# A change to a kernel

A Trainium2 kernel in Tile for eight cores. Each change is traced through the code before it is run; then its result is given, and at the end why.

## The inputs

From the reference program:

~~~python
D_MODEL = 1024
BATCH = 1
SEQ = 512
DEPTH = 2
HEAD_DIM = 64
D_MIX = D_MODEL
DIFF_WIDTH = D_MIX // 2
DIFF_HEADS = DIFF_WIDTH // (2 * HEAD_DIM)
SWA_WIDTH = D_MIX - DIFF_WIDTH
SWA_HEADS = SWA_WIDTH // HEAD_DIM
SWA_KV_HEADS = 2
SWA_GROUP = SWA_HEADS // SWA_KV_HEADS
WINDOW = 128
BLOCK = 128
ROPE_THETA = 10000.0
D_FF = -(-8 * D_MODEL // (3 * 256)) * 256
EPS = 1e-6
NEG = -1e30
DQ_DIFF = DIFF_HEADS * 2 * HEAD_DIM
DK_DIFF = DIFF_HEADS * 2 * HEAD_DIM
DV_DIFF = DIFF_HEADS * 2 * HEAD_DIM
DQ_SWA = SWA_HEADS * HEAD_DIM
DK_SWA = SWA_KV_HEADS * HEAD_DIM
DV_SWA = SWA_KV_HEADS * HEAD_DIM
SPLITS = tuple(np.cumsum([DQ_DIFF, DK_DIFF, DV_DIFF, DQ_SWA, DK_SWA])[:].tolist())
D_IN_PROJ = DQ_DIFF + DK_DIFF + DV_DIFF + DQ_SWA + DK_SWA + DV_SWA
kernel_name = "hymba_diffattn_swa_sink_sandwich_adaln"
_drawn_inputs = setup_float32
def setup_float32(seed: int = 0) -> dict:
    key = jax.random.key(0)
    ks = jax.random.split(key, 20)
    f32 = jnp.float32
    nrm = lambda k, shape, s: jax.random.normal(k, shape, f32) * s
    gain = lambda k, shape: 1.0 + 0.02 * jax.random.normal(k, shape, f32)
    return {
        "x": nrm(ks[0], (BATCH, SEQ, D_MODEL), 1.0),
        "c": nrm(ks[1], (BATCH, D_MODEL), 1.0),
        "ada_w": nrm(ks[2], (DEPTH, D_MODEL, 6 * D_MODEL), 0.5 * D_MODEL ** -0.5),
        "ada_b": nrm(ks[3], (DEPTH, 6 * D_MODEL), 0.02),
        "g_mix_pre": gain(ks[4], (DEPTH, D_MODEL)),
        "g_mix_post": gain(ks[5], (DEPTH, D_MODEL)),
        "g_ffn_pre": gain(ks[6], (DEPTH, D_MODEL)),
        "g_ffn_post": gain(ks[7], (DEPTH, D_MODEL)),
        "w_in": nrm(ks[8], (DEPTH, D_MODEL, D_IN_PROJ), D_MODEL ** -0.5),
        "lambda_q1": nrm(ks[9], (DEPTH, HEAD_DIM), 0.1),
        "lambda_k1": nrm(ks[10], (DEPTH, HEAD_DIM), 0.1),
        "lambda_q2": nrm(ks[11], (DEPTH, HEAD_DIM), 0.1),
        "lambda_k2": nrm(ks[12], (DEPTH, HEAD_DIM), 0.1),
        "subln_g": gain(ks[13], (DEPTH, 2 * HEAD_DIM)),
        "sinks": nrm(ks[14], (DEPTH, SWA_HEADS), 0.5),
        "w_out": nrm(ks[15], (DEPTH, D_MIX, D_MODEL), D_MIX ** -0.5),
        "w_gate": nrm(ks[16], (DEPTH, D_MODEL, D_FF), D_MODEL ** -0.5),
        "w_up": nrm(ks[17], (DEPTH, D_MODEL, D_FF), D_MODEL ** -0.5),
        "w_down": nrm(ks[18], (DEPTH, D_FF, D_MODEL), D_FF ** -0.5),
    }
def setup_float32(seed=0):
    import zlib
    import numpy as np
    out = dict(_drawn_inputs(seed))
    spreads = {}
    factors = {'g_mix_pre': 6.206,
     'g_mix_post': 5.997,
     'g_ffn_pre': 5.162,
     'g_ffn_post': 6.918,
     'lambda_q1': 8.0,
     'lambda_k1': 3.756,
     'lambda_q2': 3.335,
     'lambda_k2': 2.902,
     'subln_g': 6.787,
     'sinks': 8.0}
    for name, (base, spread) in spreads.items():
        noise = np.random.default_rng([zlib.crc32(name.encode()), seed]).standard_normal(out[name].shape)
        drawn = base * np.exp(spread * noise) if base else spread * noise
        out[name] = __import__('jax').numpy.asarray(drawn.astype(out[name].dtype))
    for name, factor in factors.items():
        out[name] = (out[name] * factor).astype(out[name].dtype)
    return out
def setup_inputs():
    return {k: jnp.asarray(v).astype(jnp.bfloat16) for k, v in setup_float32(0).items()}
~~~

## The kernel

This version passes the check below. Parts that the changes do not touch are left out, as marked.

~~~python
import math
import ml_dtypes
import numpy as np
import concourse.bass as bass
import concourse.tile as tile
from concourse import mybir
BF = mybir.dt.bfloat16
F32 = mybir.dt.float32
F16 = mybir.dt.float16
AF = mybir.ActivationFunctionType
ALU = mybir.AluOpType
AX = mybir.AxisListType
ET = mybir.EngineType
ALL = ("core_a", "core_b", "hbm")
GROUPS = [list(range(8))]
L = 2
D = 1024
NEG = 1e30
# ... lines 19 to 27 left out
def _tables():
    bf = ml_dtypes.bfloat16
# ... lines 30 to 34 left out
    rope = np.zeros((8, 128, 4, 64), np.float32)
    for r in range(8):
        rows = 128 * np.arange(4)[:, None] + 16 * r + np.arange(16)[None, :]
        qrows = rows.reshape(4, 2, 8).transpose(1, 0, 2).reshape(-1)
        rows = rows.reshape(-1)
        rope[r, :, 0] = -0.125 * cos[qrows][:, d].T
        rope[r, :, 1] = -0.125 * sin[qrows][:, d].T
# ... lines 42 to 71 stand in the diff
        tc.sbuf_pool(name="act", bufs=1) as ap,
        tc.psum_pool(name="ps", bufs=8) as psp,
        tc.manual_schedule(engines={ET.SP, ET.Activation, ET.PE, ET.DVE, ET.Pool}),
    ):
        def psum(shape=(128, 512), dt=F32):
            return psp.tile(list(shape), dt, name="ps", tag="ps")
        def act(*a, **k):
            return nc.scalar.activation(*a, **k)
        cT = pp.tile([128, 1], BF, name="cT")
# ... lines 81 to 104 stand in the diff
        scr32 = pp.tile([1, 1], F32, name="scr32")
        def gate(src, dt=F16):
            nc.sync.dma_start(out=(scr16 if dt == F16 else scr32)[:], in_=src)
# ... lines 108 to 115 stand in the diff
        def load_wout(l):
# ... lines 117 to 127 stand in the diff
            nc.sync.dma_start(out=t[0:96, 2, :], in_=ins["w_down"][l, 256:352, :])
            wd[l] = t
# ... lines 130 to 137 stand in the diff
        nc.vector.memset(ones_e[:], 1.0 / 128)
        epst = pp.tile([128, 1], F32, name="epst")
        nc.vector.memset(epst[:], 1e-6)
# ... lines 141 to 144 left out
        def warm(n):
            ps = psum()
            for _ in range(n):
                nc.tensor.matmul(ps[:], lhsT=ones_d[:], rhs=junk[:], start=True, stop=True, skip_group_check=True)
# ... lines 149 to 168 left out
        class Mods:
            def __init__(self, l, t0, t1):
                self.l, self.t0, self.t1, self.n = l, t0, t1, t1 - t0
            def part(self):
                l, t0, t1, n = self.l, self.t0, self.t1, self.n
                ps = psum((128, n, 2))
                for t in range(t0, t1):
                    nc.tensor.matmul(
                        ps[:, t - t0, :], lhsT=ada[l][:, 128 * t : 128 * t + 128], rhs=cact[:],
                        start=True, stop=True, skip_group_check=True,
                    )
                self.p = pp.tile([128, n], F32, name=f"mpart{l}_{t0}")
                nc.vector.tensor_reduce(self.p[:], ps[:], axis=AX.X, op=ALU.add)
            def gather(self):
                self.all = pp.tile([128, 8, self.n], F32, name=f"mall{self.l}_{self.t0}")
                with tc.collective(replica_groups=GROUPS, shared_outs=[self.all[:]], sems=1) as cc:
                    inc = cc.remote_dma_broadcast_einops(
                        self.all[:], self.p[:], remote_sem=cc.sems[0], repeat="R p f -> S p R f"
                    )
                    cc.wait_inc(cc.sems[0], inc, acquire=[self.all[:]])
            def total(self):
                l, t0, t1 = self.l, self.t0, self.t1
                m = pp.tile([128, self.n], F32, name=f"mod{l}_{t0}")
# ... lines 192 to 198 stand in the diff
                nc.tensor.matmul(ss[:], lhsT=ones[:], rhs=sq[:, k * n : (k + 1) * n], start=(k == 0), stop=(k == nchunk - 1))
            ln = ap.tile([128, n], F32, name="ln", tag=f"ln{n}", bufs=2)
            act(ln[:], ss[:], AF.Ln, bias=epst[:])
            rs = ap.tile([128, n], F32, name="rs", tag=f"rs{n}", bufs=2)
            act(rs[:], ln[:], AF.Exp, scale=-0.5)
            return rs
        def bc(t, n=32):
            return t.unsqueeze(2).to_broadcast([128, 8, n])
        def bcr(t, n=32):
            return t[:, None, :].to_broadcast([128, 8, n])
        def scale_vec(name, sc, g, plus1):
            t = pp.tile([128, 8], F32, name=name)
            nc.vector.scalar_tensor_tensor(
                t[:], in0=sc, scalar=(1.0 if plus1 else 0.0), in1=g, op0=ALU.add, op1=ALU.mult
            )
            return t
        def big(shape, dt=F32):
            return ap.tile(shape, dt, name="big", tag="big", bufs=6)
# ... lines 217 to 219 left out
        for i, nm in enumerate(["lambda_q1", "lambda_k1", "lambda_q2", "lambda_k2"]):
# ... lines 221 to 224 left out
        for i in range(2):
            nc.gpsimd.dma_start(
                out=sinkv[64 * i : 64 * i + 64, :],
                in_=ins["sinks"][:, i : i + 1].rearrange("l o -> o l").to_broadcast([64, 2]),
            )
        for u in range(2):
# ... lines 231 to 236 stand in the diff
            nc.tensor.transpose(psx[:, k, :], xrow[:, 128 * k : 128 * k + 128], ident[0:64, 0:64])
# ... lines 238 to 244 stand in the diff
        vT = pp.tile([128, 162], F32, name="vT")
        nc.vector.tensor_copy(vT[:], psb[:, 0:162])
        bT = vT[:, 0:96]
        gT = [[vT[:, 96 + 16 * i + 8 * l : 96 + 16 * i + 8 * l + 8] for l in range(L)] for i in range(4)]
# ... lines 249 to 251 left out
        nc.vector.tensor_tensor(
            xr[:].rearrange("p k (f r) -> p f k r", f=2), xT[:],
            rs0[:].rearrange("p (f r) -> p f r", f=2).unsqueeze(2).to_broadcast([128, 2, 8, 32]), op=ALU.mult,
        )
        rot32 = pp.tile([128, 128], F32, name="rot32")
        nc.vector.tensor_copy(rot32[:], rot)
# ... lines 258 to 264 stand in the diff
            b4 = lambda t: t[:, ks].unsqueeze(2).to_broadcast([128, 4, 64])
            nc.vector.tensor_tensor(xr[:, ks], xr[:, ks], b4(A1), op=ALU.mult)
            nc.vector.tensor_tensor(xr[:, ks], xr[:, ks], b4(sh1), op=ALU.add)
            nc.scalar.copy(h[:, ks], xr[:, ks])
# ... lines 269 to 275 stand in the diff
        nc.vector.tensor_reduce(lsum[:], lprod[:].rearrange("p a l e -> p (a l) e"), axis=AX.X, op=ALU.add)
        lexp = pp.tile([128, 4], F32, name="lexp")
        act(lexp[:], lsum[:], AF.Exp)
        nc.vector.tensor_tensor(lv[64:128, :], lexp[64:128, 2:4], lexp[64:128, 0:2], op=ALU.subtract)
        gsubs = pp.tile([128, 2], F32, name="gsubs")
        nsink = pp.tile([128, 2], F32, name="nsink")
        nc.vector.tensor_scalar(nsink[:], sinkv[:], -1.0, None, op0=ALU.mult)
        for l in range(L):
# ... lines 284 to 296 stand in the diff
                    nc.tensor.matmul(Aq[:, t, :], lhsT=w_in[l][k][:, c0 : c0 + 128],
                                     rhs=hx[:, k, :].rearrange("p (j b t) -> p b j t", j=4, b=2),
                                     start=first and i == 0, stop=last and i == len(hs) - 1, skip_group_check=True)
            def k_mm(k, t, first, last):
                for i, hx in enumerate(hs):
                    st, sp = first and i == 0, last and i == len(hs) - 1
                    if t < 4:
                        c0 = 512 + 128 * t
# ... lines 305 to 325 stand in the diff
                return rp
            def rope_c(rp, n, i):
                b = big([128, 8, 64], MT)
                nc.vector.tensor_tensor(b[:, 0:n], rp[:], rb(rope[:, i + 1, :], n), op=ALU.mult)
                return b
            qst = ap.tile([128, 8, 2, 32], DT, name="qst", tag="qst")
            kst = ap.tile([128, 8, 2, 64], DT, name="kst", tag="kst")
# ... lines 333 to 393 stand in the diff
                        incs[i] = cc.remote_dma_broadcast_einops(qa[:], qst[:], remote_sem=cc.sems[0], rearrange="R p S u f -> S p R u f")
# ... lines 395 to 408 stand in the diff
                    (nc.vector.tensor_copy if i == 0 else nc.scalar.copy)(
# ... lines 410 to 422 stand in the diff
                    self.i0 = 0 if unit == 0 else max(0, j - 1)
                    self.nb = j + 1 - self.i0
                    self.nk = 128 * self.nb
# ... lines 426 to 431 left out
                def maxes(self):
                    nk = self.nk
                    self.nm = ap.tile([128, 1], F32, name="nm", bufs=8)
# ... lines 435 to 454 left out
                def transp(self):
                    self.nq = nq = 64 if self.unit == 0 else 128
                    self.PT = psum((128, self.nb, nq))
                    for b in range(self.nb):
                        nc.tensor.matmul(self.PT[:, b, :], lhsT=self.P[:, 128 * b : 128 * b + 128], rhs=self.dg[:, 0:nq], start=True, stop=True, skip_group_check=True)
                def evac(self):
                    pt = ap.tile([128, 256], F16, name="pt", bufs=3)
# ... lines 462 to 487 stand in the diff
                        oa[:].rearrange("p r u j t -> p r (u j t)"), ost[:].rearrange("p r u j t -> p r (u j t)"),
                        remote_sem=cc.sems[0], rearrange="R p S f -> S p R f")
                    cc.wait_inc(cc.sems[0], inc, acquire=[oa[:]])
                oas[f] = oa
            def out_proj(f):
                y = psum((128, 8, 32))
                for dt in range(8):
                    for kc in range(8):
                        u, t = kc // 4, kc % 4
                        nc.tensor.matmul(y[:, dt, :], lhsT=w_out[l][:, kc, 128 * dt : 128 * dt + 128],
                                         rhs=oas[f][:, 2 * t : 2 * t + 2, u].rearrange("p b j t -> p j b t"),
# ... lines 499 to 504 stand in the diff
            for i in range(n + 2):
                if i < n:
                    units[i].maxes()
# ... lines 508 to 512 left out
                if 1 <= i <= n:
                    units[i - 1].transp()
# ... lines 515 to 550 stand in the diff
            def gather_h(f, h2):
                ha = pp.tile([128, 8, 8, 32], F16, name=f"ha{f}", tag=f"ha{f}")
                with tc.collective(replica_groups=GROUPS, shared_outs=[ha[:]], sems=1) as cc:
                    inc = cc.remote_dma_broadcast_einops(ha[:], h2[:], remote_sem=cc.sems[0], repeat="R p c f -> S p R c f")
# ... lines 555 to 565 stand in the diff
                n = fw[ft]
                ps = psum((128, 2, 256))
                for k in range(8):
                    for i, w in enumerate((wg[l], wu[l])):
                        nc.tensor.matmul(ps[0:n, i, :].rearrange("p (r t) -> p r t", r=8), lhsT=w[:, k, 128 * ft : 128 * ft + n],
                                         rhs=has[f][:, :, k, :], start=(k == 0 and i == 0), stop=(k == 7), skip_group_check=True)
                gus[f][ft] = ps
            def glu(f, ft):
                n, ps = fw[ft], gus[f][ft]
                th = big([128, 256])
                act(th[0:n], ps[0:n, 0, :], AF.Tanh, scale=0.5)
                a1 = big([128, 256])
                nc.vector.scalar_tensor_tensor(a1[0:n], in0=th[0:n], scalar=1.0, in1=ps[0:n, 0, :], op0=ALU.add, op1=ALU.mult)
# ... lines 579 to 653 stand in the diff
~~~

## The check

Each version is built for the chip and then run in the instruction-level simulator with its race detector on. The run must end, and the outputs must be finite and agree with the reference within bounds. A version can fail by a data race, a semaphore race, a deadlock, NaN or inf, wrong values, a read of memory that it has not written, or a refusal by the build. The simulator fills memory that was never written with NaN and refuses most reads of bytes that still belong to an earlier tile. Tile gives a tile its slot at its first write; tiles of one tag take their slots in the order in which the code first writes them, while other ready work may be reordered; a deadlock over slots is found when the kernel is built.

## Change 1, to the kernel above

~~~diff
--- before.py
+++ after.py
@@ -42,30 +42,32 @@
         rope[r, :, 2] = cos[rows][:, d].T
         rope[r, :, 3] = sin[rows][:, d].T
     rope = rope.reshape(8 * 128, 256)
-    con = np.zeros((8, 128, 1152), np.float32)
-    con[:, :, 0:128] = np.eye(128)
-    con[:, :, 128:192] = np.eye(128)[:, 0:64] + np.eye(128)[:, 64:128]
+    con = np.zeros((128, 384), np.float32)
+    con[:, 0:128] = np.eye(128)
+    con[:, 128:192] = np.eye(128)[:, 0:64] + np.eye(128)[:, 64:128]
     for m in range(128):
         h, dd = (m // 64) * 64, m % 64
         if dd < 32:
-            con[:, h + dd + 32, 256 + m] = -1.0
+            con[h + dd + 32, 256 + m] = -1.0
         else:
-            con[:, h + dd - 32, 256 + m] = 1.0
+            con[h + dd - 32, 256 + m] = 1.0
+    msk = np.zeros((8, 128, 768), np.float32)
     p = np.arange(128) % 64
     k = np.arange(128)[None, :]
     for r in range(8):
         q = (16 * (p // 8) + 8 * (r % 2) + p % 8)[:, None]
-        con[r, :, 384:512] = np.where(k <= q, NEG, 0.0)
+        msk[r, :, 0:128] = np.where(k <= q, NEG, 0.0)
         tri = np.where(k > q, NEG, 0.0)
-        con[r, :, 512:640] = tri
-        con[r, :, 1024:1152] = tri
-    return rope, con.reshape(8 * 128, 1152).astype(bf)
+        msk[r, :, 128:256] = tri
+        msk[r, :, 640:768] = tri
+    return rope, con.astype(bf), msk.reshape(8 * 128, 768).astype(bf)
 def kernel(tc: tile.TileContext, ins: dict, outs: list) -> None:
     nc = tc.nc
     out = outs[0]
-    rope_np, con_np = _tables()
+    rope_np, con_np, msk_np = _tables()
     rope_d = nc.inline_tensor(rope_np, name="rope_tab")
     con_d = nc.inline_tensor(con_np, name="con_tab")
+    msk_d = nc.inline_tensor(msk_np, name="msk_tab")
     with (
         tc.sbuf_pool(name="wts", bufs=1) as wp,
         tc.sbuf_pool(name="per", bufs=1) as pp,
@@ -81,24 +83,24 @@
         nc.sync.dma_start(out=cT[:], in_=ins["c"][0, :].rearrange("(p o) -> p o", o=1))
         ada = [wp.tile([128, 6144], BF, name=f"ada{l}") for l in range(L)]
         nc.sync.dma_start(out=ada[0][:, 0:2048], in_=ins["ada_w"][0, :, 0:2048])
+        con = pp.tile([128, 384], BF, name="con")
+        nc.sync.dma_start(out=con[:], in_=con_d[:, :])
         rowsA = pp.tile([96, 128], BF, name="rowsA")
-        nc.scalar.dma_start(out=rowsA[:], in_=ins["ada_b"][:, :].rearrange("l (t p) -> (l t) p", p=128))
+        nc.gpsimd.dma_start(out=rowsA[:], in_=ins["ada_b"][:, :].rearrange("l (t p) -> (l t) p", p=128))
         rowsB = pp.tile([66, 128], BF, name="rowsB")
         for i, nm in enumerate(["g_mix_pre", "g_mix_post", "g_ffn_pre", "g_ffn_post"]):
-            nc.scalar.dma_start(
+            nc.gpsimd.dma_start(
                 out=rowsB[16 * i : 16 * i + 16, :], in_=ins[nm][:, :].rearrange("l (t p) -> (l t) p", p=128)
             )
-        nc.scalar.dma_start(out=rowsB[64:66, :], in_=ins["subln_g"][:, :])
+        nc.gpsimd.dma_start(out=rowsB[64:66, :], in_=ins["subln_g"][:, :])
         pid = nc.sync.partition_id()
-        xrow = pp.tile([64, 1024], BF, name="xrow")
-        for j in range(4):
-            nc.sync.dma_start(
-                out=xrow[16 * j : 16 * j + 16, :], in_=ins["x"][0, bass.ds(pid * 16 + 128 * j, 16), :]
-            )
-        con = pp.tile([128, 1152], BF, name="con")
-        nc.sync.dma_start(out=con[:], in_=con_d[bass.ds(pid * 128, 128), :])
+        xrow = ap.tile([64, 1024], BF, name="xrow", tag="big", bufs=6)
+        nc.sync.dma_start(
+            out=xrow[:].rearrange("(j p) d -> j p d", p=16).unsqueeze(1),
+            in_=ins["x"][0].rearrange("(j r p) d -> j r p d", r=8, p=16)[:, bass.ds(pid, 1)],
+        )
         rope = pp.tile([128, 4, 64], F32, name="rope")
-        nc.sync.dma_start(out=rope[:].rearrange("p a b -> p (a b)"), in_=rope_d[bass.ds(pid * 128, 128), :])
+        msk = pp.tile([128, 768], BF, name="msk")
         lamv = pp.tile([128, 4, 2, 64], BF, name="lamv")
         sinkv = pp.tile([128, 2], BF, name="sinkv")
         scr16 = pp.tile([1, 1], F16, name="scr16")
@@ -108,8 +110,8 @@
         w_in = [[None] * 8 for _ in range(L)]
         w_out = [None] * L
         wg, wu, wd = [None] * L, [None] * L, [None] * L
-        def load_win(l):
-            for k in range(8):
+        def load_win(l, ks=range(8)):
+            for k in ks:
                 t = wp.tile([128, 2304], BF, name=f"win{k}", tag=f"win{k}")
                 nc.sync.dma_start(out=t[:], in_=ins["w_in"][l, 128 * k : 128 * k + 128, :])
                 w_in[l][k] = t
@@ -117,11 +119,10 @@
             t = wp.tile([128, 8, 1024], BF, name=f"wout{l}", tag="wout")
             nc.sync.dma_start(out=t[:], in_=ins["w_out"][l].rearrange("(k p) d -> p k d", p=128))
             w_out[l] = t
-        def load_gu(l):
-            for nm, lst in (("w_gate", wg), ("w_up", wu)):
-                t = wp.tile([128, 8, 352], BF, name=f"{nm}{l}", tag=nm)
-                nc.sync.dma_start(out=t[:], in_=ins[nm][l].rearrange("(k p) f -> p k f", p=128))
-                lst[l] = t
+        def load_one(l, nm, lst):
+            t = wp.tile([128, 8, 352], BF, name=f"{nm}{l}", tag=nm)
+            nc.sync.dma_start(out=t[:], in_=ins[nm][l].rearrange("(k p) f -> p k f", p=128))
+            lst[l] = t
         def load_wd(l):
             t = wp.tile([128, 3, 1024], BF, name=f"wd{l}", tag="wd")
             nc.sync.dma_start(out=t[:, 0:2, :], in_=ins["w_down"][l, 0:256, :].rearrange("(k p) d -> p k d", p=128))
@@ -130,8 +131,8 @@
         ident = con[:, 0:128]
         sel64 = con[:, 128:192]
         rot = con[:, 256:384]
-        m_swa = con[:, 384:640]
-        m_dif = con[:, 640:1152]
+        m_swa = msk[:, 0:256]
+        m_dif = msk[:, 256:768]
         ones_d = pp.tile([128, 128], BF, name="ones_d")
         nc.vector.memset(ones_d[:], 1.0 / 1024)
         ones_e = pp.tile([128, 128], BF, name="ones_e")
@@ -192,7 +193,9 @@
                 nc.vector.tensor_reduce(m[:], self.all[:].rearrange("p r n -> p n r"), axis=AX.X, op=ALU.add)
                 nc.vector.tensor_tensor(m[:], m[:], bT[:, 48 * l + t0 : 48 * l + t1], op=ALU.add)
                 return m
-        def rstd_of(sq, ones, n):
+        def rstd_of(sq, ones, n, wm=0):
+            if wm:
+                warm(wm)
             ss = psum((128, n))
             nchunk = sq.shape[-1] // n
             for k in range(nchunk):
@@ -231,6 +234,8 @@
             nc.gpsimd.memset(qbs[1][u][:], 0.0)
         gate(m0.p[0:1, 0:1], F32)
         load_win(0)
+        nc.sync.dma_start(out=rope[:].rearrange("p a b -> p (a b)"), in_=rope_d[bass.ds(pid * 128, 128), :])
+        nc.sync.dma_start(out=msk[:], in_=msk_d[bass.ds(pid * 128, 128), :])
         nc.sync.dma_start(out=ada[0][:, 2048:6144], in_=ins["ada_w"][0, :, 2048:6144])
         psx = psum((128, 8, 64), BF)
         for k in range(8):
@@ -238,7 +243,7 @@
         psb = psum((128, 512), BF)
         nc.tensor.transpose(psb[:, 0:96], rowsA[:], ident[0:96, 0:96])
         nc.tensor.transpose(psb[:, 96:162], rowsB[:], ident[0:66, 0:66])
-        sq = ap.tile([128, 512], BF, name="sq0")
+        sq = big([128, 512], BF)
         act(sq[:], psx[:].rearrange("p k r -> p (k r)"), AF.Square)
         xT = pp.tile([128, 2, 8, 32], F32, name="xT")
         nc.vector.tensor_copy(xT[:].rearrange("p f k r -> p k f r"), psx[:].rearrange("p k (f r) -> p k f r", f=2))
@@ -258,7 +263,8 @@
         mod = m0.total()
         sh1 = mod[:, 0:8]
         A1 = scale_vec("A1_0", mod[:, 8:16], gT[0][0], True)
-        h = ap.tile([128, 8, 64], F16, name="h", bufs=2)
+        h = ap.tile([128, 9, 64], F16, name="h", bufs=2)
+        nc.gpsimd.memset(h[:, 8], 0.0)
         hlo = ap.tile([128, 8, 64], F16, name="hlo")
         for i in range(2):
             ks = slice(4 * i, 4 * i + 4)
@@ -269,7 +275,7 @@
             nc.vector.tensor_tensor(hlo[:, ks], xr[:, ks], h[:, ks], op=ALU.subtract)
         id16 = pp.tile([128, 128], BF, name="id16")
         nc.vector.tensor_scalar(id16[:], ident, 16.0, None, op0=ALU.mult)
-        lprod = pp.tile([128, 2, 2, 64], F32, name="lprod")
+        lprod = big([128, 2, 2, 64])
         nc.vector.tensor_tensor(lprod[:, 0], lamv[:, 0], lamv[:, 1], op=ALU.mult)
         nc.vector.tensor_tensor(lprod[:, 1], lamv[:, 2], lamv[:, 3], op=ALU.mult)
         lsum = pp.tile([128, 4], F32, name="lsum")
@@ -284,13 +290,13 @@
             li = 0.8 - 0.6 * math.exp(-0.3 * l)
             nc.vector.tensor_scalar(lv[64:128, l : l + 1], lv[64:128, l : l + 1], -li, None, op0=ALU.add)
             nc.vector.tensor_scalar(gsubs[:, l : l + 1], gsub[l], 1.0 - li, None, op0=ALU.mult)
-        m0r, m1 = Mods(0, 16, 48), Mods(1, 0, 48)
+        m0r, m1a, m1b = Mods(0, 16, 48), Mods(1, 0, 16), Mods(1, 16, 48)
         fw = [128, 128, 96]
         for l in range(L):
             hs = [h, hlo] if l == 0 else [h]
             DT = F32 if l == 0 else F16
             rotm = rot32[:] if l == 0 else rot
-            Aq, Bk, V0, V1 = psum((128, 8, 64)), psum((128, 6, 64)), psum((64, 512)), psum((64, 128))
+            Aq, Bk, V0, V1 = psum((128, 8, 64)), psum((128, 6, 64)), psum(), psum((128, 128))
             def q_mm(k, t, first, last):
                 c0 = 128 * t if t < 4 else 1536 + 128 * (t - 4)
                 for i, hx in enumerate(hs):
@@ -305,21 +311,28 @@
                         nc.tensor.matmul(Bk[:, t, :], lhsT=w_in[l][k][:, c0 : c0 + 128], rhs=hx[:, k, :],
                                          start=st, stop=sp, skip_group_check=True)
                     else:
-                        v = t - 4
-                        for p0 in (0, 64):
-                            nc.tensor.matmul(Bk[p0 : p0 + 64, t, :], lhsT=w_in[l][k][:, 2048 + 64 * v : 2112 + 64 * v],
-                                             rhs=hx[:, k, :], start=False, stop=sp, skip_group_check=True)
+                        nc.tensor.matmul(Bk[:, t, :], lhsT=wks[:, k, t - 4, :, :].rearrange("p a e -> p (a e)"), rhs=hx[:, k, :],
+                                         start=st, stop=sp, skip_group_check=True)
+            hflat = h[:].rearrange("p k r -> p (k r)")
             def v_mm(k):
-                nc.tensor.matmul(V0[:], lhsT=h[:, k, :], rhs=w_in[l][k][:, 1024:1536], start=(k == 0), stop=(k == 7))
-                nc.tensor.matmul(V1[:], lhsT=h[:, k, :], rhs=w_in[l][k][:, 2176:2304], start=(k == 0), stop=(k == 7))
+                lh = hflat[:, 64 * k : 64 * k + 128]
+                nc.tensor.matmul(V0[:], lhsT=lh, rhs=w_in[l][k][:, 1024:1536], start=(k == 0), stop=(k == 7))
+                nc.tensor.matmul(V1[:], lhsT=lh, rhs=w_in[l][k][:, 2176:2304], start=(k == 0), stop=(k == 7))
+            wks = ap.tile([128, 8, 2, 2, 64], BF, name="wks")
+            for k in range(8):
+                nc.gpsimd.tensor_copy(
+                    wks[:, k], w_in[l][k][:, 2048:2176].rearrange("p (v e) -> p v e", v=2).unsqueeze(2).to_broadcast([128, 2, 2, 64])
+                )
             rb = lambda t, n: t[:, None, :].to_broadcast([128, n, 64])
             MT = F32 if l == 0 else F16
-            def rope_a(src, n, i):
-                raw = ap.tile([128, 8, 64], DT, name="raw", tag="raw", bufs=2)
+            def rope_raw(src, n):
+                raw = big([128, 8, 64], DT)
                 nc.scalar.copy(raw[:, 0:n], src[:])
+                return raw
+            def rope_a(src, n, i, eng=nc.vector):
                 a = big([128, 8, 64], MT)
-                nc.vector.tensor_tensor(a[:, 0:n], src[:], rb(rope[:, i, :], n), op=ALU.mult)
-                return raw, a
+                eng.tensor_tensor(a[:, 0:n], src[:, 0:n], rb(rope[:, i, :], n), op=ALU.mult)
+                return a
             def rope_b(raw, n, i):
                 rp = psum((128, n, 64))
                 nc.tensor.matmul(rp[:], lhsT=rotm, rhs=raw[:, 0:n], start=True, stop=True)
@@ -333,61 +346,71 @@
             vst = ap.tile([64, 8, 192], F16, name="vst")
             qa = pp.tile([128, 8, 2, 32], DT, name=f"qa{l}")
             ka = pp.tile([128, 8, 2, 64], DT, name=f"ka{l}")
-            va = pp.tile([128, 4, 192], F16, name=f"va{l}")
+            va = pp.tile([128, 4, 256], F16, name="va", tag="va")
             def q_add(a, b):
                 for u in range(2):
                     v = lambda t: t[:, 4 * u : 4 * u + 4, :].rearrange("p h (b r) -> p (h b) r", b=2)
                     nc.vector.tensor_tensor(qst[:, :, u, :], v(a), v(b), op=ALU.add)
             def k_add(a, b):
-                for u, n0, n in ((0, 0, 4), (1, 4, 2)):
-                    g = 8 // n
-                    v = lambda t: t[:, n0 : n0 + n, :].unsqueeze(2).to_broadcast([128, n, g, 64])
-                    nc.vector.tensor_tensor(kst[:, :, u, :].rearrange("p (a g) r -> p a g r", g=g), v(a), v(b), op=ALU.add)
+                kd = lambda t: t[:, 0:4, :].unsqueeze(2)
+                ko = kst[:, :, 0, :].rearrange("p (a g) r -> p a g r", g=2)
+                nc.vector.tensor_tensor(ko[:, :, 0:1], kd(a), kd(b), op=ALU.add)
+                nc.scalar.copy(ko[:, :, 1:2], ko[:, :, 0:1])
+                v = lambda t: t[:, 4:6, :].unsqueeze(2).to_broadcast([128, 2, 4, 64])
+                nc.vector.tensor_tensor(kst[:, :, 1, :].rearrange("p (a g) r -> p a g r", g=4), v(a), v(b), op=ALU.add)
             def v_out():
                 nc.scalar.copy(
                     vst[:, :, 0:128].rearrange("p (h m) e -> p h m e", m=2),
-                    V0[:].rearrange("p (h e) -> p h e", h=4).unsqueeze(2).to_broadcast([64, 4, 2, 128]),
+                    V0[0:64, :].rearrange("p (h e) -> p h e", h=4).unsqueeze(2).to_broadcast([64, 4, 2, 128]),
                 )
                 nc.scalar.copy(
                     vst[:, :, 128:192].rearrange("p (v g) e -> p v g e", v=2),
-                    V1[:].rearrange("p (v e) -> p v e", v=2).unsqueeze(2).to_broadcast([64, 2, 4, 64]),
+                    V1[0:64, :].rearrange("p (v e) -> p v e", v=2).unsqueeze(2).to_broadcast([64, 2, 4, 64]),
                 )
             if l == 0:
                 for k in range(8):
+                    for t in range(6):
+                        k_mm(k, t, k == 0 and t == 0, k == 7)
+                    if k == 7:
+                        v_mm(k)
                     for t in range(8):
                         q_mm(k, t, k == 0 and t == 0, k == 7)
-                    for t in range(6):
+                    if k < 7:
+                        v_mm(k)
+                rk = rope_raw(Bk, 6)
+                ka_ = rope_a(Bk, 6, 2)
+                pk = rope_b(rk, 6, 2)
+                rq = rope_raw(Aq, 8)
+                kb_ = rope_c(pk, 6, 2)
+                pq = rope_b(rq, 8, 0)
+                qa_ = rope_a(rq, 8, 0, nc.gpsimd)
+                k_add(ka_, kb_)
+                q_add(qa_, rope_c(pq, 8, 0))
+                v_out()
+                m0r.part()
+            else:
+                for t in range(6):
+                    for k in range(8):
                         k_mm(k, t, k == 0 and t == 0, k == 7)
-                    v_mm(k)
-                rq, qa_ = rope_a(Aq, 8, 0)
-                rk, ka_ = rope_a(Bk, 6, 2)
-                v_out()
-                pq = rope_b(rq, 8, 0)
-                pk = rope_b(rk, 6, 2)
-                q_add(qa_, rope_c(pq, 8, 0))
-                k_add(ka_, rope_c(pk, 6, 2))
-                m0r.part()
-                order = (2, 0, 1)
-            else:
+                rk = rope_raw(Bk, 6)
+                ka_ = rope_a(Bk, 6, 2)
                 for t in range(8):
                     for k in range(8):
                         q_mm(k, t, k == 0 and t == 0, k == 7)
-                rq, qa_ = rope_a(Aq, 8, 0)
-                for t in range(6):
-                    for k in range(8):
-                        k_mm(k, t, k == 0 and t == 0, k == 7)
-                pq = rope_b(rq, 8, 0)
-                rk, ka_ = rope_a(Bk, 6, 2)
+                    if t == 3:
+                        pk = rope_b(rk, 6, 2)
+                k_add(ka_, rope_c(pk, 6, 2))
+                rq = rope_raw(Aq, 8)
+                qa_ = rope_a(Aq, 8, 0)
+                for k in range(8):
+                    v_mm(k)
+                    if k == 2:
+                        pq = rope_b(rq, 8, 0)
                 q_add(qa_, rope_c(pq, 8, 0))
-                for k in range(4):
-                    v_mm(k)
-                pk = rope_b(rk, 6, 2)
-                for k in range(4, 8):
-                    v_mm(k)
-                k_add(ka_, rope_c(pk, 6, 2))
                 v_out()
-                order = (0, 1, 2)
-            with tc.collective(replica_groups=GROUPS, shared_outs=[qa[:], ka[:], va[:]], sems=3) as cc:
+                m1b.part()
+            order = (1, 0, 2)
+            with tc.collective(replica_groups=GROUPS, shared_outs=[qa[:], ka[:], va[:, :, 0:192]], sems=3) as cc:
                 incs = {}
                 for i in order:
                     if i == 0:
@@ -395,14 +418,20 @@
                     elif i == 1:
                         incs[i] = cc.remote_dma_broadcast_einops(ka[:], kst[:], remote_sem=cc.sems[1], rearrange="R p S u f -> S p R u f")
                     else:
-                        incs[i] = cc.remote_dma_broadcast_einops(va[:], vst[:], remote_sem=cc.sems[2], rearrange="R (j p) S e -> S (R p) j e", sizes=dict(p=16, S=8))
+                        incs[i] = cc.remote_dma_broadcast_einops(va[:, :, 0:192], vst[:], remote_sem=cc.sems[2], rearrange="R (j p) S e -> S (R p) j e", sizes=dict(p=16, S=8))
                 for i in order:
-                    cc.wait_inc(cc.sems[i], incs[i], acquire=[(qa, ka, va)[i][:]])
+                    cc.wait_inc(cc.sems[i], incs[i], acquire=[(qa[:], ka[:], va[:, :, 0:192])[i]])
+            if l == 1:
+                m1b.gather()
+                gate(ka[0:1, 0, 0, 0:1])
+                load_one(1, "w_gate", wg)
+                load_one(1, "w_up", wu)
+                load_wd(1)
             if l == 0:
                 m0r.gather()
                 gate(ka[0:1, 0, 0, 0:1], F32)
                 load_wout(0)
-                load_gu(0)
+                load_one(0, "w_gate", wg)
             qb = qbs[l]
             for u in range(2):
                 for i in range(2):
@@ -410,13 +439,16 @@
                         qb[u][64 * i : 64 * i + 64, :, 64 * i : 64 * i + 64].rearrange("p j (r t) -> p j r t", t=8),
                         qa[64 * i : 64 * i + 64, :, u, :].rearrange("p r (j t) -> p j r t", j=4),
                     )
+            nc.gpsimd.tensor_copy(va[:, :, 192:256], va[:, :, 128:192])
             kv = [ka[:, :, u, :].rearrange("p r (j t) -> p j r t", j=4) for u in range(2)]
             tsw = []
             for j in range(4):
                 t = pp.tile([128, 257], F32, name=f"tsw{j}", tag=f"tsw{j}")
                 nc.gpsimd.tensor_copy(t[:, 256:257], nsink[:, l : l + 1])
                 tsw.append(t)
-            O = [psum((128, 2, 2, 64)) for _ in range(2)]
+            O = [psum((128, 384)) for _ in range(2)]
+            Od = [o[:, 0:128].rearrange("p (j q) -> p j q", j=2) for o in O]
+            Os = [o[:, 128:384].rearrange("p (j q) -> p j q", j=2) for o in O]
             class Unit:
                 def __init__(self, unit, j):
                     self.unit, self.j = unit, j
@@ -462,26 +494,33 @@
                     self.pt = pt[:, 0 : self.nb * self.nq].rearrange("p (b q) -> p b q", b=self.nb)
                     nc.scalar.copy(self.pt, self.PT[:])
                 def av(self):
-                    o = O[self.j // 2][:, self.unit, self.j % 2, :]
+                    u, j = self.unit, self.j
+                    o = (Od, Os)[u][j // 2][:, j % 2, :]
                     for b in range(self.nb):
-                        st, sp = b == 0, b == self.nb - 1
-                        if self.unit == 0:
-                            nc.tensor.matmul(o, lhsT=va[:, b, 0:128], rhs=self.pt[:, b, :], start=st, stop=sp, skip_group_check=True)
-                        else:
-                            for i in range(2):
-                                nc.tensor.matmul(o[64 * i : 64 * i + 64, :], lhsT=va[:, self.i0 + b, 128:192], rhs=self.pt[:, b, 64 * i : 64 * i + 64], start=st, stop=sp, skip_group_check=True)
-            osts, oas = [None, None], [None, None]
-            def sub_norm(f):
-                od, os_ = O[f][:, 0], O[f][:, 1]
+                        nc.tensor.matmul(o, lhsT=va[:, self.i0 + b, 128 * u : 128 * u + 128], rhs=self.pt[:, b, :],
+                                         start=(b == 0), stop=(b == self.nb - 1), skip_group_check=True)
+            oas, subs = [None, None], [None, None]
+            perm = lambda t: t.rearrange("p j (s t) -> p s j t", t=8)
+            def sub_a(f):
                 sqc = ap.tile([128, 128], BF, name="sqc", bufs=2)
-                act(sqc[:], od.rearrange("p j r -> p (j r)"), AF.Square)
+                act(sqc[:], Od[f].rearrange("p j r -> p (j r)"), AF.Square)
+                ss = psum((128, 128))
+                nc.tensor.matmul(ss[:], lhsT=ones_e[:], rhs=sqc[:], start=True, stop=True)
+                subs[f] = [ss]
+            def sub_b(f):
                 tmp = ap.tile([128, 2, 64], F32, name="odg", bufs=2)
-                nc.vector.tensor_scalar(tmp[:], od, gsubs[:, l : l + 1], None, op0=ALU.mult)
-                rs = rstd_of(sqc, ones_e, 128)
+                nc.vector.tensor_scalar(tmp[:], Od[f], gsubs[:, l : l + 1], None, op0=ALU.mult)
+                ln = ap.tile([128, 128], F32, name="ln", tag="ln128", bufs=2)
+                act(ln[:], subs[f][0][:], AF.Ln, bias=epst[:])
+                rs = ap.tile([128, 128], F32, name="rs", tag="rs128", bufs=2)
+                act(rs[:], ln[:], AF.Exp, scale=-0.5)
                 ost = ap.tile([128, 8, 2, 2, 8], F16, name="ost", bufs=2)
-                perm = lambda t: t.rearrange("p j (s t) -> p s j t", t=8)
+                for i in range(2):
+                    nc.scalar.copy(ost[64 * i : 64 * i + 64, :, 1], perm(Os[f][64 * i : 64 * i + 64, :, 64 * i : 64 * i + 64]))
+                subs[f] = (tmp, rs, ost)
+            def sub_c(f):
+                tmp, rs, ost = subs[f]
                 nc.vector.tensor_tensor(ost[:, :, 0], perm(tmp[:]), perm(rs[:].rearrange("p (j r) -> p j r", j=2)), op=ALU.mult)
-                nc.scalar.copy(ost[:, :, 1], perm(os_))
                 oa = pp.tile([128, 8, 2, 2, 8], F16, name=f"oa{f}", tag=f"oa{f}")
                 with tc.collective(replica_groups=GROUPS, shared_outs=[oa[:]], sems=1) as cc:
                     inc = cc.remote_dma_broadcast_einops(
@@ -499,6 +538,7 @@
                                          start=(kc == 0 and dt == 0), stop=(kc == 7), skip_group_check=True)
                 return y
             units = [Unit(u, j) for u, j in ((0, 0), (0, 1), (1, 0), (1, 1), (0, 2), (0, 3), (1, 2), (1, 3))]
+            wps = {}
             n = len(units)
             units[0].scores()
             units[1].scores()
@@ -515,36 +555,44 @@
                     units[i - 1].evac()
                 if 2 <= i:
                     units[i - 2].av()
+                if i == 5:
+                    sub_a(0)
                 if i == 6:
-                    sub_norm(0)
+                    sub_b(0)
+                if i == 7:
+                    sub_c(0)
+                if i == 8:
+                    sub_a(1)
             if l == 0:
                 mr = m0r.total()
-                gt1, sh2, sc2, gt2 = mr[:, 0:8], mr[:, 8:16], mr[:, 16:24], mr[:, 24:32]
             else:
-                gt1, sh2, sc2, gt2 = mod1[:, 16:24], mod1[:, 24:32], mod1[:, 32:40], mod1[:, 40:48]
+                mr = m1b.total()
+            gt1, sh2, sc2, gt2 = mr[:, 0:8], mr[:, 8:16], mr[:, 16:24], mr[:, 24:32]
             G1 = scale_vec(f"G1_{l}", gt1, gT[1][l], False)
             A2 = scale_vec(f"A2_{l}", sc2, gT[2][l], True)
             G2 = scale_vec(f"G2_{l}", gt2, gT[3][l], False)
+            sub_b(1)
+            sub_c(1)
             y0 = out_proj(0)
-            sub_norm(1)
             if l == 0:
                 gate(oas[1][0:1, 0, 0, 0, 0:1])
-                load_wd(0)
-                nc.sync.dma_start(out=ada[1][:], in_=ins["ada_w"][1, :, :])
-            def post_norm(f, y, gg, dst=None):
-                sq = ap.tile([128, 256], BF, name="sqh", bufs=3)
+                load_one(0, "w_up", wu)
+            def post_norm(x, y, gg, dst=None, wm=0):
+                w = y.shape[-1]
+                sq = ap.tile([128, 8 * w], BF, name="sqh", tag=f"sqh{w}", bufs=3)
                 act(sq[:], y[:].rearrange("p k r -> p (k r)"), AF.Square)
-                t = big([128, 8, 32])
-                nc.vector.tensor_tensor(t[:], y[:], bc(gg), op=ALU.mult)
-                rs = rstd_of(sq, ones_d, 32)
-                nc.vector.tensor_tensor(t[:], t[:], bcr(rs), op=ALU.mult)
-                nc.vector.tensor_tensor(xT[:, f] if dst is None else dst, xT[:, f], t[:], op=ALU.add)
-            def norm_mod(f, A, B, dst):
-                sq = ap.tile([128, 256], BF, name="sqh", bufs=3)
+                t = big([128, 8, w])
+                nc.vector.tensor_tensor(t[:], y[:], bc(gg, w), op=ALU.mult)
+                rs = rstd_of(sq, ones_d, w, wm)
+                nc.vector.tensor_tensor(t[:], t[:], bcr(rs, w), op=ALU.mult)
+                nc.vector.tensor_tensor(x if dst is None else dst, x, t[:], op=ALU.add)
+            def norm_mod(f, A, B, dst, wm=0):
+                w = 32
+                sq = ap.tile([128, 256], BF, name="sqh", tag="sqh32", bufs=3)
                 act(sq[:], xT[:, f].rearrange("p k r -> p (k r)"), AF.Square)
                 t = big([128, 8, 32])
                 nc.vector.tensor_tensor(t[:], xT[:, f], bc(A), op=ALU.mult)
-                rs = rstd_of(sq, ones_d, 32)
+                rs = rstd_of(sq, ones_d, w, wm)
                 nc.vector.tensor_tensor(t[:], t[:], bcr(rs), op=ALU.mult)
                 nc.vector.tensor_tensor(dst, t[:], bc(B), op=ALU.add)
             has = [None, None]
@@ -555,11 +603,14 @@
                     cc.wait_inc(cc.sems[0], inc, acquire=[ha[:]])
                 has[f] = ha
             h2s = [ap.tile([128, 8, 32], F16, name="h2", bufs=2) for _ in range(2)]
-            post_norm(0, y0, G1)
-            norm_mod(0, A2, sh2, h2s[0])
+            post_norm(xT[:, 0], y0, G1)
+            norm_mod(0, A2, sh2, h2s[0][:])
             gather_h(0, h2s[0])
+            if l == 0:
+                gate(has[0][0:1, 0, 0, 0:1])
+                load_wd(0)
             y1 = out_proj(1)
-            post_norm(1, y1, G1)
+            post_norm(xT[:, 1], y1, G1, wm=3)
             acts = [[None] * 3 for _ in range(2)]
             gus = [[None] * 3 for _ in range(2)]
             def gate_up(f, ft):
@@ -579,75 +630,101 @@
                 a2 = ap.tile([128, 256], F16, name="a2", bufs=6)
                 nc.vector.scalar_tensor_tensor(a2[0:n], in0=a1[0:n], scalar=0.5 / 16, in1=ps[0:n, 1, :], op0=ALU.mult, op1=ALU.mult)
                 acts[f][ft] = a2
-            gate_up(0, 2)
-            norm_mod(1, A2, sh2, h2s[1])
+            norm_mod(1, A2, sh2, h2s[1][:], wm=3)
             gather_h(1, h2s[1])
             if l == 0:
                 gate(has[1][0:1, 0, 0, 0:1])
-                load_win(1)
-            gate_up(0, 0)
-            gate_up(0, 1)
-            if l == 0:
-                m1.part()
-                m1.gather()
-            glu(0, 2)
-            glu(0, 0)
-            glu(0, 1)
+                nc.sync.dma_start(out=ada[1][:, 0:2048], in_=ins["ada_w"][1, :, 0:2048])
+                load_win(1, range(7))
+            for ft in (2, 0, 1):
+                gate_up(0, ft)
+                glu(0, ft)
             for ft in (2, 0, 1):
                 gate_up(1, ft)
                 glu(1, ft)
+                if l == 0 and ft == 0:
+                    m1a.part()
+                    m1a.gather()
             nc.scalar.preload_act_table_set("natural_log_exp_and_others")
             if l == 0:
-                mod1 = m1.total()
-            yas = [None, None]
-            def down(f):
-                yst = ap.tile([128, 8, 8, 32], F16, name=f"yst{f}", tag=f"yst{f}")
-                for d2 in range(4):
-                    yp = psum((128, 2, 256))
+                mod1a = m1a.total()
+            pieces = [(0, 0, 32), (1, 0, 32)] if l == 0 else [(0, 0, 32), (1, 0, 16), (1, 16, 16)]
+            def down(i):
+                f, r0, rn = pieces[i]
+                yst = ap.tile([128, 8, 8, rn], F16, name=f"yst{l}_{i}", tag=f"yst{i}")
+                c = 64 // rn
+                for d in range(8 // c):
+                    yp = psum((128, c, 8 * rn))
                     for ft in (2, 0, 1):
-                        for i in range(2):
-                            dt = 2 * d2 + i
-                            nc.tensor.matmul(yp[:, i, :], lhsT=wd[l][0 : fw[ft], ft, 128 * dt : 128 * dt + 128], rhs=acts[f][ft][0 : fw[ft], :],
-                                             start=(ft == 2 and i == 0), stop=(ft == 1), skip_group_check=True)
-                    eng = nc.vector.tensor_copy if d2 % 2 == 0 else nc.scalar.copy
-                    eng(yst[:, :, 2 * d2 : 2 * d2 + 2, :].rearrange("p s c r -> p c s r"), yp[:].rearrange("p c (s r) -> p c s r", s=8))
-                ya = pp.tile([128, 8, 8, 32], F16, name=f"ya{f}", tag=f"ya{f}")
-                with tc.collective(replica_groups=GROUPS, shared_outs=[ya[:]], sems=1) as cc:
-                    inc = cc.remote_dma_broadcast_einops(ya[:], yst[:], remote_sem=cc.sems[0], rearrange="R p S c f -> S p R c f")
-                    cc.wait_inc(cc.sems[0], inc, acquire=[ya[:]])
-                yas[f] = ya
-            def reduce_y(f):
-                y = psum((128, 8, 32))
+                        for i2 in range(c):
+                            dt = c * d + i2
+                            nc.tensor.matmul(
+                                yp[:, i2, :].rearrange("p (s r) -> p s r", s=8),
+                                lhsT=wd[l][0 : fw[ft], ft, 128 * dt : 128 * dt + 128],
+                                rhs=acts[f][ft][0 : fw[ft], :].rearrange("p (s r) -> p s r", s=8)[:, :, r0 : r0 + rn],
+                                start=(ft == 2 and i2 == 0), stop=(ft == 1), skip_group_check=True)
+                    eng = nc.vector.tensor_copy if d % 2 == 0 else nc.scalar.copy
+                    eng(yst[:, :, c * d : c * d + c, :].rearrange("p s c r -> p c s r"), yp[:].rearrange("p c (s r) -> p c s r", s=8))
+                return yst
+            def reduce_y(i):
+                rn = pieces[i][2]
+                y = psum((128, 8, rn))
                 for r in range(8):
-                    nc.tensor.matmul(y[:], lhsT=id16[:], rhs=yas[f][:, r], start=(r == 0), stop=(r == 7))
+                    nc.tensor.matmul(y[:], lhsT=id16[:], rhs=yas[i][:, r], start=(r == 0), stop=(r == 7))
                 return y
-            down(0)
-            down(1)
+            ysts = [down(i) for i in range(len(pieces))]
+            yas = [pp.tile([128, 8, 8, p[2]], F16, name=f"ya{l}_{i}", tag=f"ya{i}") for i, p in enumerate(pieces)]
+            with tc.collective(replica_groups=GROUPS, shared_outs=[t[:] for t in yas], sems=len(pieces)) as cc:
+                incs = [
+                    cc.remote_dma_broadcast_einops(ya[:], yst[:], remote_sem=sem, rearrange="R p S c f -> S p R c f")
+                    for ya, yst, sem in zip(yas, ysts, cc.sems)
+                ]
+                for ya, inc, sem in zip(yas, incs, cc.sems):
+                    cc.wait_inc(sem, inc, acquire=[ya[:]])
+            xs = [xT[:, f, :, r0 : r0 + rn] for f, r0, rn in pieces]
             if l == 0:
                 gate(yas[1][0:1, 0, 0, 0:1])
+                load_win(1, [7])
+                nc.sync.dma_start(out=ada[1][:, 2048:6144], in_=ins["ada_w"][1, :, 2048:6144])
                 load_wout(1)
-                load_gu(1)
-                load_wd(1)
-                h = ap.tile([128, 8, 64], F16, name="h", bufs=2)
-                A1 = scale_vec("A1_1", mod1[:, 8:16], gT[0][1], True)
-            for f in range(2):
-                y = reduce_y(f)
-                if l == 0:
-                    post_norm(f, y, G2)
-                    norm_mod(f, A1, mod1[:, 0:8], h[:, :, 32 * f : 32 * f + 32])
-                    continue
-                xo = ap.tile([128, 8, 32], BF, name="xo", bufs=2)
-                post_norm(f, y, G2, dst=xo[:])
-                pso = psum((32, 1024), BF)
+                h = ap.tile([128, 9, 64], F16, name="h", bufs=2)
+                nc.gpsimd.memset(h[:, 8], 0.0)
+                A1 = scale_vec("A1_1", mod1a[:, 8:16], gT[0][1], True)
+                hd = lambda f: h[:, 0:8, 32 * f : 32 * f + 32]
+                y = reduce_y(0)
+                post_norm(xs[0], y, G2, wm=2)
+                y = reduce_y(1)
+                norm_mod(0, A1, mod1a[:, 0:8], hd(0), wm=2)
+                post_norm(xs[1], y, G2, wm=3)
+                norm_mod(1, A1, mod1a[:, 0:8], hd(1), wm=4)
+                warm(4)
+                continue
+            xos, fins = [None] * 3, [None] * 3
+            def emit(i):
+                rn = pieces[i][2]
+                pso = psum((rn, 1024), BF)
                 for k in range(8):
-                    nc.tensor.transpose(pso[:, 128 * k : 128 * k + 128], xo[:, k, :], ident)
-                orow = big([32, 1024], BF)
+                    nc.tensor.transpose(pso[:, 128 * k : 128 * k + 128], xos[i][:, k, :], ident)
+                orow = big([rn, 1024], BF)
                 nc.vector.tensor_copy(orow[:, 0:512], pso[:, 0:512])
                 nc.scalar.copy(orow[:, 512:1024], pso[:, 512:1024])
-                fin = pp.tile([128, 2, 1024], BF, name=f"fin{f}", tag=f"ya{f}")
+                nj, j0 = rn // 16, (0, 2, 3)[i]
+                fin = pp.tile([128, nj, 1024], BF, name=f"fin{i}", tag=f"ya{i}")
                 with tc.collective(replica_groups=GROUPS, shared_outs=[fin[:]], sems=1) as cc:
                     inc = cc.remote_dma_broadcast_einops(fin[:], orow[:], remote_sem=cc.sems[0], repeat="R (j p) f -> S (R p) j f", sizes=dict(p=16, S=8))
                     cc.wait_inc(cc.sems[0], inc, acquire=[fin[:]])
                 nc.sync.dma_start(
-                    out=out[0].rearrange("(j q) d -> q j d", q=128)[:, 2 * f : 2 * f + 2, :], in_=fin[:]
+                    out=out[0].rearrange("(j q) d -> q j d", q=128)[:, j0 : j0 + nj, :], in_=fin[:]
                 )
+            def last_norm(i, y, wm):
+                xos[i] = ap.tile([128, 8, pieces[i][2]], BF, name=f"xo{i}")
+                post_norm(xs[i], y, G2, dst=xos[i][:], wm=wm)
+            y = reduce_y(0)
+            last_norm(0, y, 2)
+            y = reduce_y(1)
+            emit(0)
+            last_norm(1, y, 2)
+            y = reduce_y(2)
+            emit(1)
+            last_norm(2, y, 2)
+            emit(2)
~~~

### Trace

1. The hunks in order.
- `_tables`: `con` shrinks to a shared [128,384]; the per-core masks move to `msk` [8,128,768]; `msk_d` is added.
- Loads: `con` goes without `pid`; `rowsA`/`rowsB` move to the gpsimd queue; `xrow` joins tag `big` and becomes one DMA; `rope` and `msk` load after `load_win(0)`.
- Loaders: `load_win` gains `ks`, `load_one` is new, and most later weight loads are regrouped.
- `rstd_of` gains `wm`. `sq0` and `lprod` become `big`. `h` gets a ninth block.
- `Mods(1, ...)` splits into 0:16 and 16:48.
- QKV: `V0`/`V1` use 128 partitions, `wks` is new, and rope is split into `rope_raw` and `rope_a`, with one product on gpsimd.
- `va` becomes [128,4,256] with a shared tag. `O` becomes [128,384]. `sub_norm` splits into a, b, c.
- Tail: pieces of 32/16/16 rows, one collective for all `ya`, and `emit`/`last_norm`.

2. Tables. Old `m_swa` was columns 384:640 and `m_dif` 640:1152. Subtracting 384 gives 0:256 and 256:768, the new slices. Tri moves 512→128 and 1024→640. `rot` stays at 256:384. The values agree.

3. `xrow`. Source: `"(j r p) d -> j r p d"` with r=8, p=16, then `ds(pid, 1)`, gives [4,1,16,1024] and row 128j+16·pid+p, as the four old DMAs did. Destination: `"(j p) d -> j p d"` with `unsqueeze(1)`, partition 16j+p. Does p, a later dimension, step whole partitions? As written, yes. The Trainium skill's DMA page warns that an SBUF-side pattern whose non-leading dimension steps partitions builds but mis-addresses, except through a DGE shape register. Here steps of 16 rows × 4 and one row × 16 form a single run of 64 partitions, which can be expressed with dim 0 alone, though the source cannot merge alike. How it is lowered is not printed. This stays an open risk: taken literally, most of `xrow` would be left unwritten.

4. `big`: slots are 2048 bytes ([128,8,64] F32). `xrow` is 1024×2 = 2048, `sq0` 1024, `lprod` 1024, all fitting. Layer 0 rope holds `rk`, `ka_`, `rq`, `kb_`, `qa_` and the last `rope_c`: six. Their readers all precede the next allocation in code order, so no slot waits on later code.

5. Padded `h`. `hflat[:, 64*k : 64*k + 128]` at k=0 covers blocks 0 and 1, at k=3 blocks 3 and 4, at k=7 blocks 7 and 8. Block 8 is written by `nc.gpsimd.memset(h[:, 8], 0.0)` in both layers. Rows 64:128 of `V0` hold finite products and `v_out` reads `V0[0:64, :]` only. Is `hlo` needing a ninth block? `v_mm` uses `h` alone, so no.

6. `wks[:, k]` is [v,a,e] from columns 2048:2176 broadcast over a; `wks[:, k, t-4]` flattens to 128 columns, the same 64 twice. That reproduces the old two halves. For t=4,5 `st` is false; the t=0, k=0 matmul cleared the bank's bits over all four quadrants, so the first write overwrites and later ones add. `wks` is assigned before the first `k_mm` call, and its copies read `w_in` tiles loaded earlier.

7. Rope operands. The gpsimd `rope_a(rq, 8, 0, nc.gpsimd)` reads `rq`, a `big` SBUF tile, and `rope` in SBUF; no PSUM operand reaches gpsimd. `Bk` and `Aq` reads stay on ACT or DVE. In `k_add`, `ko` is [128,4,2,64]; slot 0 is added, slot 1 copied from it, and the other unit broadcasts 2×4. All of `kst` is written.

8. `va`. The broadcast fills 0:192, then `va[:, :, 192:256]` copies 128:192 on gpsimd before any `av`. Could layer 1's remote write hit a peer still reading layer 0's slot? The tile is declared as `shared_outs` and acquired by `wait_inc`; tag reuse of this kind is carried by the collective's ready signal, and `va`'s layer 0 readers precede it in code.

9. `O`: 384×4 = 1536 bytes, one bank. `av` for u=1 gives [128,128]; with duplicated v, partitions 64i with columns 64i are the wanted diagonal, and `sub_b` copies exactly those. Each unit's b loop ends before another unit's `start` in the bank, and a start clears bits, not finished data.

10. The sub schedule. At i=5 `av` has done units 0..3, all of `O[0]`: `sub_a(0)` is complete. At i=8 units 4 and 5 are done, so `Od[1]` is complete; unit 7 writes `Os[1]` at i=9, and `sub_b(1)` follows the loop. A bank clash between the ACT read and that matmul is ordered by the bank dependency. PSUM at i=5: two `O`, scores 5..7, one PT, `ss`: about seven of eight on the printed lines; the scores body is left out.

11. Loads. `m1a` reads `ada[1]` columns 0:2048, loaded after the `has[1]` gate; `m1b` reads 2048:6144, loaded after `yas[1]`. `load_win(1, range(7))` reuses slots whose layer 0 readers are all earlier; tile 7 follows. `w_up` for layer 0 comes before `gate_up`, `wd` before `down`, and for layer 1 the three loads follow the `ka` gate. `mr` columns are 16..47 in both layers, so `gt1, sh2, sc2, gt2` keep their places.

12. `down`. rn=32: c=2, d=0..3, [128,2,256], 2048 bytes. rn=16: c=4, d=0..1, [128,4,128], 2048 bytes. Only i2=0 at ft=2 starts; the others find clear bits, and ft=0 and 1 add. `rhs` takes rows r0:r0+rn of each sender's 32. `post_norm` uses w=16 with eight chunks from 8·16 columns. Every shape matches.

13. Output. `pso` is [32,1024] or [16,1024] BF, 2048 bytes per partition. `fin` with nj=1 is 2048 bytes, equal to `ya1`/`ya2`; nj=2 is 4096 like `ya0`. j0 of 0, 2, 3 maps to row groups {0,1}, 2, 3. `fin{i}` takes the slot after `reduce_y(i)` has read it, since `emit(i)` comes later. The net SBUF growth is small, on weights near 93 KiB.

14. Weighing. No certain fault was found. The riskiest access is the `xrow` destination of step 3; nothing printed closes it except that its two partition dimensions form one unbroken run, which suggests that it is resolved as 64 partitions. If taken literally it would be met first, as a read of unwritten bytes at the `psx` transposes. Second is the slot count around `ss`, where releases precede in code order. The expected result is a pass.

Verdict before the run: it passes the check (chance of passing: 72 in 100).

### Result

The version read memory that it had not written, or went out of bounds.

~~~text
concourse.bass_interp.WorkerFailure: Worker process crashed during simulation: 1 (exit code 1), 2 (exit code 1), 3 (exit code 1), 4 (exit code 1), 5 (exit code 1), 6 (exit code 1), 7 (exit code 1), 8 (exit code 1)
Worker 1 raised ValueError: xrow_125: access pattern [[16384, 4], [1, 16384]] at element offset 0, with 2-byte elements, spans bytes [0, 32768) of each partition, counted from the tensor's first byte there, but the tensor's bytes there are [0, 2048). On trn2 a run past the end does not wrap into the next partition: it lands on whatever is allocated after the tensor in the same one. Keep the access inside the tensor, or allocate one tensor that covers the whole range
(The other workers' errors are in this exception's `raised`, and on stderr.)
~~~

## Trying a fix

Step 3 of the trace found this fault: in `[[16384, 4], [1, 16384]]` the second run is `p` merged with `d`, 16·1024 elements, hence 32768 bytes against `xrow`'s 2048. A repair must keep each destination's partitions in dimension 0; the one tried here uses one DMA per `j`.

~~~diff
--- before.py
+++ after.py
@@ -96,8 +96,8 @@
         pid = nc.sync.partition_id()
         xrow = ap.tile([64, 1024], BF, name="xrow", tag="big", bufs=6)
-        nc.sync.dma_start(
-            out=xrow[:].rearrange("(j p) d -> j p d", p=16).unsqueeze(1),
-            in_=ins["x"][0].rearrange("(j r p) d -> j r p d", r=8, p=16)[:, bass.ds(pid, 1)],
-        )
+        for j in range(4):
+            nc.sync.dma_start(
+                out=xrow[16 * j : 16 * j + 16, :], in_=ins["x"][0, bass.ds(pid * 16 + 128 * j, 16), :]
+            )
         rope = pp.tile([128, 4, 64], F32, name="rope")
         msk = pp.tile([128, 768], BF, name="msk")
~~~

Each destination is now 16 partitions by 1024 elements, 2048 bytes per partition, and the four cover partitions 0 to 63; the passing kernel used the same accesses. The tile stays in tag `big` at 2048 bytes, so no space is added. The run stopped at its first load, so later parts of the large change, such as slot reuse, the padded `h` and the pieces of `down`, are still unproved. Their traced shapes and orders agree, which favours a pass. Chance of passing: 80 in 100.

The patched version passed the check.

The pass confirms that four loads with 16 partitions in dim 0 each are accepted, and that nothing later in the change fails the check; the patched version was not run on a chip. The patch cures the fault and adds no order; it gives up folding four loads into one. The forecast's "The run stopped at its first load" is false: the loads into `cT`, `ada[0]` and `con` stand before `xrow`'s on the same queue.

## Why change 1 failed

The rule is in the Trainium skill's DMA page: an SBUF-side access takes its partitions from dim 0, and a run past the tensor's end stays in the same partition. The message states the second half. Before the change, the slices `xrow[16 * j : 16 * j + 16, :]` kept the partitions in dim 0.

A chip would likely be harmed too: that page reports such DMAs measured on trn2 building and landing in unrelated SBUF bytes, and rows p = 1 to 15 of each group would stay unloaded. This kernel on a chip: not run.

The trace in hindsight. Step 3 found the line and the rule, then leaned on the two dimensions forming "a single run of 64 partitions, which can be expressed with dim 0 alone". That merge was assumed. The same step notes that the source "cannot merge alike", and the code splits j out and adds `unsqueeze(1)`, so dim 0 has only 4 entries. Multiplying out the later dims in bytes would have shown the overrun before the run.

Step 14 repeated the assumption. It also placed the failure at the `psx` transposes, while the DMA itself is refused.

Step 13's sizes hold for the layer 1 tiles; the slot of tag `ya1` is larger, sized by its layer 0 tile of 8 × 8 × 32 × 2 = 4096 bytes, and `fin1` fits in it. Step 14's second risk, the slot count around `ss`, is unchanged in the patched version, which passes the check.

To carry over. When several row-block DMAs are folded into one, write out the SBUF side's pattern. The partitions must all lie in dim 0, except for a destination walked through a DGE shape register. The bytes that the later dims span, by their steps and counts, must stay inside the tensor's bytes per partition; for dense dims, as here, that span is the product of their counts times the element size.
